# A change to a kernel

A Trainium2 kernel in Tile. Each change is traced through the code before it is run; then its result is given, and at the end why.

## The inputs

From the reference program:

~~~python
D_MODEL = 1024
BATCH = 1
SEQ = 256
DEPTH = 1
DEC_BATCH = 1
DEC_SEQ = 1024
PAST_LEN = 512
GRID_W = 64
D_BRANCH = 512
D_POOL = D_BRANCH
POOL_WINDOWS = (2, 4, 8, 16)
N_POOL_GROUPS = 4
POOL_GROUP = D_POOL // N_POOL_GROUPS
D_SGU = D_BRANCH
N_SGU_GROUPS = 4
SGU_GROUP = D_SGU // N_SGU_GROUPS
CHUNK = 128
D_MLSTM = D_BRANCH
N_MLSTM_HEADS = 4
HEAD_DIM = D_MLSTM // N_MLSTM_HEADS
MLSTM_CHUNK = 64
N_BRANCH = 3
D_FF = 4 * D_MODEL
EPS = 1e-6
IN_WIDTHS = (D_POOL, D_SGU, D_SGU, D_MLSTM, D_MLSTM, D_MLSTM, D_MLSTM, 4 * N_MLSTM_HEADS)
D_IN = D_POOL + 2 * D_SGU + 4 * D_MLSTM + 4 * N_MLSTM_HEADS + N_BRANCH * D_MODEL
kernel_name = "hybrid_pool_sgu_mlstm_diffusion_step"
_drawn_inputs = setup_inputs
def setup_inputs(seed: int = 0) -> dict:
    key = jax.random.key(seed)
    ks = jax.random.split(key, 25)
    f32 = jnp.float32
    H, Dh, D = N_MLSTM_HEADS, HEAD_DIM, D_MODEL
    def nrm(k, shape, s):
        return jax.random.normal(k, shape, f32) * s
    f_bias = 3.0 + 3.0 * jnp.linspace(0.0, 1.0, H, dtype=f32)
    b_i = nrm(ks[12], (DEPTH, 2 * H), 0.1)
    b_f = jnp.tile(f_bias, 2)[None, :] + nrm(ks[13], (DEPTH, 2 * H), 0.1)
    return {
        "x_prompt": nrm(ks[0], (BATCH, SEQ, D), 1.0),
        "x_sample": nrm(ks[1], (DEC_BATCH, DEC_SEQ, D), 1.0),
        "state_C": nrm(ks[2], (DEC_BATCH, DEPTH, 2, H, Dh, Dh), 0.1),
        "state_n": nrm(ks[3], (DEC_BATCH, DEPTH, 2, H, Dh), 0.1),
        "state_m": 1.0 + nrm(ks[4], (DEC_BATCH, DEPTH, 2, H), 0.5),
        "c": nrm(ks[5], (DEC_BATCH, D), 1.0),
        "c_ctx": nrm(ks[6], (D,), 1.0),
        "w_ada": nrm(ks[7], (DEPTH, D, 6 * D), 0.5 * D ** -0.5),
        "b_ada": nrm(ks[8], (DEPTH, 6 * D), 0.01),
        "g_norm1": 1.0 + nrm(ks[9], (DEPTH, D), 0.05),
        "g_norm2": 1.0 + nrm(ks[10], (DEPTH, D), 0.05),
        "w_in": nrm(ks[11], (DEPTH, D, D_IN), D ** -0.5),
        "b_gates": jnp.concatenate([b_i, b_f], axis=-1),
        "w_pool": nrm(ks[14], (DEPTH, N_POOL_GROUPS, POOL_GROUP, POOL_GROUP), POOL_GROUP ** -0.5),
        "pool_scale": 1.0 + nrm(ks[15], (DEPTH, D_POOL), 0.1),
        "g_sgu": 1.0 + nrm(ks[16], (DEPTH, D_SGU), 0.05),
        "w_sgu": nrm(ks[17], (DEPTH, N_SGU_GROUPS, CHUNK, CHUNK), CHUNK ** -0.5),
        "b_sgu": 1.0 + nrm(ks[18], (DEPTH, N_SGU_GROUPS, CHUNK), 0.1),
        "g_mlstm": 1.0 + nrm(ks[19], (DEPTH, D_MLSTM), 0.05),
        "w_branch": nrm(ks[20], (DEPTH, N_BRANCH, D_BRANCH, D), D_BRANCH ** -0.5),
        "w_out": nrm(ks[21], (DEPTH, D, D), D ** -0.5),
        "w_ff1": nrm(ks[22], (DEPTH, D, D_FF), D ** -0.5),
        "w_ff2": nrm(ks[23], (DEPTH, D_FF, D), D_FF ** -0.5),
        "g_final": 1.0 + nrm(ks[24], (D,), 0.05),
    }
def setup_inputs(seed=0):
    import zlib
    import numpy as np
    out = dict(_drawn_inputs(seed))
    spreads = {}
    factors = {'state_C': 5.62,
     'state_n': 8.0,
     'state_m': 8.0,
     'pool_scale': 3.369,
     'g_sgu': 5.996,
     'b_sgu': 3.218,
     'g_mlstm': 23.32,
     'g_norm2': 4.325}
    for name, (base, spread) in spreads.items():
        noise = np.random.default_rng([zlib.crc32(name.encode()), seed]).standard_normal(out[name].shape)
        drawn = base * np.exp(spread * noise) if base else spread * noise
        out[name] = __import__('jax').numpy.asarray(drawn.astype(out[name].dtype))
    for name, factor in factors.items():
        out[name] = (out[name] * factor).astype(out[name].dtype)
    return out
~~~

## The kernel

This version passes the check below. Parts that the changes do not touch are left out, as marked.

~~~python
from contextlib import ExitStack
import concourse.bass as bass
import concourse.tile as tile
from concourse import mybir
from concourse._compat import with_exitstack
F32 = mybir.dt.float32
F32R = mybir.dt.float32r
AF = mybir.ActivationFunctionType
ALU = mybir.AluOpType
PSUM = bass.MemoryType.PSUM
DRAM = bass.MemoryType.DRAM
P = 128
D = 1024
KT = D // P
NSAMP = 1024
T = 1280
NT = T // P
GROUPS = ((0, 512), (512, 512), (1024, 256))
H = 4
# ... lines 20 to 25 left out
NTMP, NRAW, NHL = 5, 2, 3
POOL_LO = (2, 5)
I_XP, I_SU, I_Q, I_K, I_V, I_O, I_BR = 0, 4, 8, 12, 16, 20, 24
C_COND, C_BA, C_G1, C_G2, C_PS, C_GS, C_GM, NCOLS = 0, 16, 32, 40, 48, 52, 56, 60
class Pinned:
    def __init__(self, tc, eng):
        self.tc, self.eng = tc, eng
    def __getattr__(self, op):
        def run(*args, **kw):
            return self.tc.keep_in_program_order(getattr(self.eng, op)(*args, **kw))
        return run
@with_exitstack
def hybrid_step(
    ctx: ExitStack,
    tc: tile.TileContext,
    xs, cols, consts, sel8, w_ada, b_ada, w_in, w_sv, w_gate, bg, m0, w_branch, w_out,
    w_ff1, w_ff2, w_pool, w_sgu, b_sgu, pcnt, state, gfin,
    y_out, st_out, m_out,
):
    nc = tc.nc
    engines = nc.vector, nc.scalar, nc.gpsimd, nc.tensor
    V, A, G, PE = engines
    SP = nc.sync
# ... lines 49 to 55 stand in the diff
    def slot(name, dt=F32R):
        return sp.tile([P, 512], dt, tag="s", name=name)
    def tmp(name, dt=F32):
        return tp.tile([P, 512], dt, tag="t", name=name)
    def ps_mm(name):
        return pp.tile([P, 512], F32, tag="mm", name=name, bufs=3)
    def ps_sd(name):
        return pp.tile([P, 512], F32, tag="sd", name=name, bufs=5)
    def small(shape, name, bufs=4):
        return cp.tile(shape, F32, tag=f"sm{shape[-1]}", name=name, bufs=bufs)
    def fetch_w(src, name):
        raw = wp.tile([P, 1024], F32, tag="raw", name=f"raw_{name}")
        SP.dma_start(raw, src)
        return raw
    def load_w(src, name, raw=None, eng=V):
        raw = fetch_w(src, name) if raw is None else raw
        hi = wp.tile([P, 1024], F32R, tag="hi", name=f"hi_{name}", bufs=NHL)
        lo = wp.tile([P, 1024], F32R, tag="lo", name=f"lo_{name}", bufs=NHL)
        A.copy(hi, raw)
        eng.tensor_tensor(lo, raw, hi.bitcast(F32), ALU.subtract)
        return hi, lo
    def split_pair(name):
        parts = []
        for g in (0, 1):
            hi, lo = slot(f"{name}h{g}"), slot(f"{name}l{g}")
# ... lines 81 to 84 left out
    def split_part(name, g):
        if g < 2:
            return slot(f"{name}h{g}"), slot(f"{name}l{g}")
        c = slot(f"{name}c")
        return c[:, 0:256], c[:, 256:512]
    def put_split(part, val):
        hi, lo = part
        V.tensor_copy(hi, val)
        V.tensor_tensor(lo, val, hi.bitcast(F32), ALU.subtract)
    def dense(ps, w, acts, g, ks=range(KT)):
        n = GROUPS[g][1]
        whi, wlo = w
        for k in ks:
            ahi, alo = acts[k][g]
            s = slice(k * P, (k + 1) * P)
            PE.matmul(ps[:, :n], whi[:, s], ahi, start=k == 0, stop=False)
            PE.matmul(ps[:, :n], whi[:, s], alo, start=False, stop=False)
            PE.matmul(ps[:, :n], wlo[:, s], ahi, start=False, stop=k == KT - 1)
    def rstd_of(ssq, n, name):
        r = small([P, 16], f"rs_{name}")
        V.tensor_scalar(r[:, :n], ssq, 1.0 / n_of[name[0]], EPS, ALU.mult, ALU.add)
# ... lines 106 to 109 left out
    shl = cp.tile([P, KT, 4], F32R, name="shl")
    z = cp.tile([P, 10 * D], F32, name="z")
    cp.tile([P, 24], F32, name="pad1")
    cst = cp.tile([P, 3 * P + 2], F32, name="cst")
    SP.dma_start(ccol, cols)
    SP.dma_start(cst, consts)
    ident = cst[:, 0:P]
    masks = (cst[:, P : 2 * P], cst[:, 2 * P : 3 * P])
    neghalf = cp.tile([P, 16], F32, name="neghalf")
    V.memset(neghalf, -0.5)
# ... lines 120 to 125 stand in the diff
    for i in range(4):
        SP.dma_start(xt[i], xs[i])
    def norm_rows(x, n, name):
        sq = small([P, 2], f"sq_{name}")
        for hf in (0, 1):
            junk = tmp(f"junk_{name}{hf}")
            A.activation(junk, x[:, hf * 512 : hf * 512 + 512], AF.Square, accum_out=sq[:, hf : hf + 1])
        s1 = small([P, 1], f"s1_{name}")
        V.tensor_tensor(s1, sq[:, 0:1], sq[:, 1:2], ALU.add)
        return rstd_of(s1, 1, name)
    def transpose_cols(src, g, k, name):
        ps = ps_sd(f"pt_{name}{g}_{k}")
        for i in range(GROUPS[g][1] // P):
            PE.transpose(ps[:, i * P : (i + 1) * P], src[i][:, k * P : (k + 1) * P], ident)
        return ps
    def modulate_cols(dst, ps, g, k, a, sh, name):
        n, j = GROUPS[g][1], 1 if g == 2 else 0
        val = tmp(f"val_{name}{g}_{k}")
        A.activation(val[:, :n], ps[:, :n], AF.Identity, bias=sh[:, k, j : j + 1], scale=a[:, k, j : j + 1])
        part = split_part(f"{name}{k}", g)
        put_split(part, val[:, :n])
# ... lines 147 to 162 left out
    scond = cp.tile([P, KT, 2], F32, name="scond")
# ... lines 164 to 173 left out
    uT = [[] for _ in range(KT)]
    mrows = [wp.tile([P, 1024], F32, tag=t, name=f"mrow_{t}", bufs=NHL) for t in ("hi", "lo")]
    pms, los = {}, []
    def mod_split(b, ks=range(KT), behind=2):
# ... lines 178 to 180 left out
        for k in ks:
# ... lines 182 to 186 left out
            while los and (k == KT - 1 or los[0][0] <= k - behind):
                k2, w2 = los.pop(0)
                PE.matmul(pm[0:4, :], sh0[:, k2, :], w2, start=False, stop=k2 == KT - 1)
    def mod_cols(b):
        half = b % 2
        kk = slice(half * 4, half * 4 + 4)
# ... lines 193 to 198 left out
        dst = sh1 if b < 2 else a1
# ... lines 200 to 202 left out
    V, A, G, PE = (Pinned(tc, e) for e in engines)
# ... lines 204 to 248 left out
    V, A, G, PE = engines
    wgh = wp.tile([P, KT, 100], F32R, tag="hi", name="wg_hi", bufs=NHL)
    wgl = wp.tile([P, KT, 100], F32R, tag="lo", name="wg_lo", bufs=NHL)
    for i in range(2):
        ks = slice(4 * i, 4 * i + 4)
# ... lines 254 to 257 left out
    for g in (1, 2):
        scale_rows(g)
        t0, n = GROUPS[g]
# ... lines 261 to 270 left out
    for g in range(3):
        t0, n = GROUPS[g]
        pg = ps_sd(f"pg{g}")
        for k in range(KT):
            ahi, alo = uT[k][g]
# ... lines 276 to 285 left out
    A.activation(z2, z2, AF.Exp, scale=-1.0)
# ... lines 287 to 299 left out
    for lo_, hi_, smp in ((0, NSAMP, True), (NSAMP, T, False)):
# ... lines 301 to 331 left out
    A.activation(z5, z3, AF.Exp, scale=-1.0)
# ... lines 333 to 335 left out
    for qi, src in enumerate((zi, z5, z4)):
        pc = ps_sd(f"pc{qi}")
# ... lines 338 to 343 left out
    dsel = tmp("dsel")[0:R36, 0:160].rearrange("p (q j c) -> p q j c", q=2, j=8)
    for qi, src in enumerate((dec, mprev)):
        V.tensor_tensor(
            dsel[:, qi], src.unsqueeze(1).to_broadcast([R36, 8, NT]),
            sel[0:36, :].unsqueeze(2).to_broadcast([R36, 8, NT]), ALU.mult)
    ones36 = tmp("ones36")[0:R36, 0:P]
    V.memset(ones36, 1.0)
    pd = ps_sd("pd")
# ... lines 352 to 356 left out
    for g in range(3):
        t0, n = GROUPS[g]
        r = slot(f"rhl{g}")
        V.memset(r.bitcast(F32), 0.0)
        V.tensor_copy(r[0:36, :n], z2[:, t0 : t0 + n])
        V.tensor_tensor(r[64:100, :n], z2[:, t0 : t0 + n], r[0:36, :n].bitcast(F32), ALU.subtract)
        rhl.append(r)
# ... lines 364 to 389 stand in the diff
            G.tensor_tensor(acc[j][0:1, :], acc[j][0:1, :], bt, ALU.add)
            G.dma_start(scr_mod[j : j + 1, b * 512 : (b + 1) * 512], acc[j][0:1, :])
    knat = z[:, 0:1280].rearrange("p (c t) -> p c t", t=P)
    vaug = z[:, 1280:2570].rearrange("p (c t) -> p c t", t=129)
    vs = z[:, 2570:5150].rearrange("p (c d t) -> p c d t", d=2, t=129)
    S = z[:, 5150:7730].rearrange("p (c d t) -> p c d t", d=2, t=129)
    so = z[:, 7730:9010]
    hn2 = [z[:, 9010 + i * 512 : 9522 + i * 512].rearrange("p (c t) -> p c t", t=P) for i in range(2)]
    def proj(idx, name, evict, eng=V):
        w, ps = begun.pop(name, (None, None))
        w = w or load_w(w_in[idx], name, eng=eng)
        for g in range(3):
            if ps is None or g > 0:
                ps = ps_mm(f"p_{name}{g}")
                dense(ps, w, uT, g)
            evict(g, ps)
    def head_proj(h):
        tiles = {}
        kq = slot(f"kq{h}", F32)
        for nm, idx, sc in (("k", I_K, float(P) ** -0.5), ("v", I_V, 1.0), ("q", I_Q, 1.0)):
            lst = tiles[nm] = []
# ... lines 411 to 420 left out
    def head(h, kT, vT, qT):
        for g in range(3):
            t0, n = GROUPS[g]
# ... lines 424 to 456 left out
        def ev_o(g, ps):
            t0, n = GROUPS[g]
            A.activation(so[:, t0 : t0 + n], ps[:, :n], AF.Sigmoid)
        ssq = small([P, 16], f"ssq{h}")
        for g in range(3):
            t0, n = GROUPS[g]
# ... lines 463 to 468 left out
            pw, qw = [], []
# ... lines 470 to 515 left out
            part = [tmp(f"yc{h}_{g}_{i}", F32R)[:, :n] for i in range(2)]
# ... lines 517 to 527 left out
    for q in range(2):
        wq = [load_w(w_sv[q, hf], f"sv{q}_{hf}", eng=G) for hf in range(2)]
        for i in range(NT):
# ... lines 531 to 534 left out
            for k in range(KT):
                whi, wlo = wq[k // 4]
# ... lines 537 to 544 left out
    V.reduce_sum(vs1, vsq, axis=mybir.AxisListType.X)
# ... lines 546 to 551 left out
    for gi, win in reversed(list(enumerate(POOL_WINDOWS))):
# ... lines 553 to 574 left out
        def winsum(src, dst, lo_, hi_, at, eng=V):
            w, left, right = 2, 1, 0
# ... lines 577 to 586 left out
            for a, b, l, r_ in reversed(need):
                eng.tensor_tensor(at(dst, a, b), at(src, a - l, b - l), at(src, a + r_, b + r_), ALU.add)
                src, dst = dst, src
            return src
        ca = winsum(A1, A2, 8, 72, lambda t, a, b: t[:, :, a:b], G)
        A.copy(B1[:, 8:24, :], ca[:, :, 8:72])
        rb_ = winsum(B1, B2, 8, 24, lambda t, a, b: t[:, a:b, :])
        V.tensor_tensor(
            rb_[:, 8:24, :], rb_[:, 8:24, :],
            pinv[:, 0:NSAMP].rearrange("p (r c) -> p r c", c=GRID_W), ALU.mult)
        ce = winsum(E1, E2, 8, 264, lambda t, a, b: t[:, a:b], G)
        G.tensor_tensor(ce[:, 8:264], ce[:, 8:264], pinv[:, NSAMP:], ALU.mult)
        for g in range(3):
            t0, n = GROUPS[g]
            if g < 2:
                src = rb_[:, 8 + g * 8 : 16 + g * 8, :].rearrange("p r c -> p (r c)")
            else:
                src = ce[:, 8:264]
            (G if g == 2 else V).tensor_tensor(xp[g][:, :n], src, xp[g][:, :n], ALU.subtract)
            ps = ps_sd(f"pp{gi}_{g}")
            PE.matmul(ps[:, :n], wpt[:, gi, :], xp[g][:, :n], start=True, stop=True)
            part = [tmp(f"ya{gi}_{g}_{i}", F32R)[:, :n] for i in range(2)]
            sc = ccol[:, C_PS + gi : C_PS + gi + 1]
            A.activation(part[0], ps[:, :n], AF.Copy, scale=sc)
# ... lines 611 to 621 stand in the diff
            t0, n = GROUPS[g]
            ncn = n // P
            ps = ps_sd(f"mx{ci}_{g}")
            for c in range(ncn):
                PE.matmul(
                    ps[:, c * P : (c + 1) * P], vn[t0 // P + c][:, ci * P : (ci + 1) * P], wst[:, ci, :],
                    start=True, stop=True)
            mt = tmp(f"mt{ci}_{g}")
            V.scalar_tensor_tensor(
# ... lines 631 to 680 stand in the diff
                    V.tensor_tensor(sg[:, :n], pb[:, :n], sg[:, :n], ALU.mult)
                    V.tensor_tensor(mg(d, g), mg(d, g), sg[:, :n], ALU.add)
    mT = [[] for _ in range(KT)]
    for g in range(3):
        for k in range(KT):
            part = split_part(f"m{k}", g)
            A.copy(part[0], mg(k, g))
            V.tensor_tensor(part[1], mg(k, g), part[0].bitcast(F32), ALU.subtract)
            mT[k].append(part)
    for i in range(NT):
        G.dma_start(xt[i], xs[i])
    def bcast_rows(off, name):
        tl = []
        for j in range(2):
            for hf in range(2):
                t = slot(f"{name}{j}{hf}", F32)
                G.dma_start(t, scr_mod[j : j + 1, off + hf * 512 : off + (hf + 1) * 512].partition_broadcast(P))
                tl.append(t)
        return tl
    gt1 = bcast_rows(0, "gt1")
    a2 = cp.tile([P, KT, 2], F32, name="a2")
    sh2 = cp.tile([P, KT, 2], F32, name="sh2")
    for j in range(2):
        G.dma_start(sh2[:, :, j], scr_mod[j, D : 2 * D].rearrange("(k p) -> p k", p=P))
        G.dma_start(a2[:, :, j], scr_mod[j, 2 * D : 3 * D].rearrange("(k p) -> p k", p=P))
    g2v = ccol[:, C_G2 : C_G2 + 8].unsqueeze(2).to_broadcast([P, 8, 2])
    V.scalar_tensor_tensor(a2, a2, 1.0, g2v, ALU.add, ALU.mult)
    raw2 = [[None] * KT for _ in range(2)]
# ... lines 709 to 715 stand in the diff
        V.reduce_sum(fs, fsq[:, tiles[0] : tiles[-1] + 1, :], axis=mybir.AxisListType.X)
        r = rstd_of(fs, len(tiles), f"f{g}")
        j = 1 if g == 2 else 0
        for qt in range(4):
# ... lines 720 to 726 stand in the diff
                    A.activation(v, xv, AF.Copy, scale=r[:, ii : ii + 1])
                else:
                    V.tensor_scalar(v, xv, r[:, ii : ii + 1], None, ALU.mult)
                xn.append(v)
            for kk in range(2):
                k = qt * 2 + kk
                ps = ps_sd(f"pt2{g}_{k}")
                for ii in range(n // P):
                    PE.transpose(ps[:, ii * P : (ii + 1) * P], xn[ii][:, kk * P : (kk + 1) * P], ident)
                if g == 2:
                    c = slot(f"u2{k}c")
                    u2c[k] = hi, lo = c[:, 0:256], c[:, 256:512]
                    A.activation(ps[:, :n], ps[:, :n], AF.Identity, bias=sh2[:, k, j : j + 1], scale=a2[:, k, j : j + 1])
                    V.tensor_copy(hi, ps[:, :n])
                    V.tensor_tensor(lo, ps[:, :n], hi.bitcast(F32), ALU.subtract)
                    continue
                rf = raw2[g][k] = slot(f"u2r{k}_{g}", F32)
                A.activation(rf, ps[:, :n], AF.Identity, bias=sh2[:, k, j : j + 1], scale=a2[:, k, j : j + 1])
                if g == 0 or k >= 4:
                    hi, lo = slot(f"u2h{k}_{g}"), slot(f"u2l{k}_{g}")
                    V.tensor_copy(hi, rf)
                    V.tensor_tensor(lo, rf, hi.bitcast(F32), ALU.subtract)
                    u2s[f"B{1 + k // 4}{1 + g}", k % 4] = hi, lo
# ... lines 750 to 762 stand in the diff
                    PE.matmul(ps[:, :256], mh[:, o : o + P], wlo[:, s], start=False, stop=k == KT - 1)
                gt = gt1[(2 if g == 2 else 0) + q // 2][:, (q % 2) * 256 : (q % 2) * 256 + 256]
                V.tensor_tensor(ps[:, :256], ps[:, :256], gt, ALU.mult)
                xq = xt[i][:, q * 256 : (q + 1) * 256]
                V.tensor_tensor(xq, xq, ps[:, :256], ALU.add)
# ... lines 768 to 899 stand in the diff
            A.dma_start(scr_h[fp][:, 0, :], a1)
            A.dma_start(scr_h[fp][:, 2, :], b1)
            A.dma_start(scr_h[fp][:, 3, :], b2)
            at = slice(fp % 4 * P, fp % 4 * P + P)
            A.dma_start(scr_c[0][fp // 4][:, :, at], self.hc.rearrange("p (q c) -> p q c", c=P))
            for s1, s2, s3, s4, x11, x12, x21, x22 in ((c1, c2, c3, c4, ca1, cb1, ca2, cb2), (x1, x2, a2_, x4, a1, b1, a2_, b2)):
                V.tensor_tensor(s1, x21, x22, ALU.add)
                V.tensor_tensor(s2, s1, x11, ALU.subtract)
                V.tensor_tensor(s3, x11, x21, ALU.subtract)
                V.tensor_tensor(s4, x12, s2, ALU.subtract)
            G.dma_start(scr_c[1][fp // 4][:, :, at], sc.rearrange("p (q c) -> p q c", c=P))
            for i, t in enumerate((x1, x2, a2_, x4)):
                G.dma_start(scr_s[fp][:, i, :], t)
    def second_sums(fp):
        q = [zs(16 + i) for i in range(4)]
        for r in range(2):
            SP.dma_start(zs(16 + 2 * r, 2), w_ff2[2 * fp + r])
        b11, b12, b21, b22 = q
        for out, x, y in ((b11, b12, b11), (b12, b22, b12), (b22, b22, b11), (b21, b22, b21)):
# ... lines 919 to 940 stand in the diff
    ctx.enter_context(pb)
    q2 = pb.enter_context(tc.tile_pool(name="q2", bufs=1, reuse_waits="tile"))
    p2 = pb.enter_context(tc.tile_pool(name="p2", bufs=8, space=PSUM, reuse_waits="tile"))
    gt2 = []
    for j in range(2):
        for hf in range(2):
            t = q2.tile([P, 512], F32, name=f"gt2{j}{hf}")
            G.dma_start(t, scr_mod[j : j + 1, 3 * D + hf * 512 : 3 * D + (hf + 1) * 512].partition_broadcast(P))
            gt2.append(t)
    gf = [q2.tile([P, 512], F32, name=f"gf{hf}") for hf in range(2)]
    for hf in range(2):
        G.dma_start(gf[hf], gfin[0:1, hf * 512 : hf * 512 + 512].partition_broadcast(P))
    R1, R2 = (0, 1, 2, 3, 8), (4, 5, 6, 7, 9)
    acc = {nm: [q2.tile([P, 512], F32, name=f"acc{nm}{j}") for j in range(5)] for nm in "UW"}
    PRODUCTS = {
        1: (scr_h, 0, 0, (0, 0)), 2: (scr_h, 2, 0, (1, 0)), 3: (scr_s, 3, 1, (1, 1)), 4: (scr_h, 3, 0, 2),
        5: (scr_s, 0, 1, 0), 6: (scr_s, 1, 1, 3), 7: (scr_s, 2, 1, 1),
    }
    FREE = (0, 2, 16, 18, 12, 14, 4, 6, 8, 10)
    def split2(raw, room):
        hi, lo = room("h"), room("l")
        A.copy(hi, raw)
        V.tensor_tensor(lo, raw, hi.bitcast(F32), ALU.subtract)
        return hi, lo
# ... lines 965 to 972 stand in the diff
                return (first4 if fp < 1 else six)(f"r{i}_{fp}{x}")
            return q2.tile([P, 512], F32R, tag=f"r{x}", name=f"r{i}_{fp}{x}", bufs=NFP)
        return split2(raw, room)
    def left(src, i, fp):
        raw = zs(FREE[fp] + 1) if n_ == 0 and fp < len(FREE) else first4(f"l{i}_{fp}r", F32)
        SP.dma_start(raw, src)
        def room(x):
            if n_ == 0 and fp < 3:
                return (first4, six, ring)[fp](f"l{i}_{fp}{x}")
            return (six if x == "h" else ring)(f"l{i}_{fp}{x}")
        return split2(raw, room)
    def left_context(part, at, i, j):
        raw = tmp2(f"c{i}_{j}r")
        SP.dma_start(raw, scr_c[part][j][:, at, :])
        return split2(raw, lambda x: q2.tile([P, 512], F32R, tag=f"c{x}", name=f"c{i}_{j}{x}", bufs=4))
    def gated_add(t, tok, hf):
        gt = gt2[(2 if tok >= 8 else 0) + hf]
        xs_ = xt[tok][:, hf * 512 : hf * 512 + 512]
        V.tensor_tensor(t, t, gt, ALU.mult)
# ... lines 992 to 1003 left out
        A.activation(x0, x0, AF.Copy, scale=r)
# ... lines 1005 to 1038 left out
    for n_, i in enumerate((1, 2, 6, 7, 4, 5, 3)):
        scr, at, part, cols_ = PRODUCTS[i]
# ... lines 1041 to 1052 left out
        for fp in range(NFP):
            src = scr_t[fp][:, cols_, :] if isinstance(cols_, int) else w_ff2[2 * fp + cols_[0], :, cols_[1] * 512 : cols_[1] * 512 + 512]
# ... lines 1055 to 1140 left out
def kernel(**inputs):
# ... lines 1142 to 1147 left out
    for name in _INS:
        arrays[f"in_{name}"] = a[name]
        args.append(nc.dram_tensor(f"in_{name}", a[name].shape, mybir.dt.from_np(a[name].dtype), kind="ExternalInput").ap())
    for shape, name in _OUTS:
        args.append(nc.dram_tensor(f"out_{name}", shape, F32, kind="ExternalOutput").ap())
# ... lines 1153 to 1161 left out
~~~

## The check

Each version is built for the chip and then run in the instruction-level simulator with its race detector on. The run must end, and the outputs must be finite and agree with the reference within bounds. A version can fail by a data race, a semaphore race, a deadlock, NaN or inf, wrong values, a read of memory that it has not written, or a refusal by the build. The simulator fills memory that was never written with NaN and refuses most reads of bytes that still belong to an earlier tile. Tile gives a tile its slot at its first write; tiles of one tag take their slots in the order in which the code first writes them, while other ready work may be reordered; a deadlock over slots is found when the kernel is built.

## Change 1, to the kernel above

~~~diff
--- before.py
+++ after.py
@@ -49,7 +49,7 @@
     cp = ctx.enter_context(tc.tile_pool(name="cp", bufs=1))
     dp = ctx.enter_context(tc.tile_pool(name="dp", bufs=1, space=DRAM))
     pa, pw = ExitStack(), ExitStack()
-    sp = pa.enter_context(tc.tile_pool(name="sp", bufs=60))
+    sp = pa.enter_context(tc.tile_pool(name="sp", bufs=59))
     wp = pw.enter_context(tc.tile_pool(name="wp", bufs=NRAW))
     tp = pw.enter_context(tc.tile_pool(name="tp", bufs=NTMP))
     pp = pa.enter_context(tc.tile_pool(name="pp", bufs=3, space=PSUM))
@@ -120,6 +120,7 @@
     a1 = cp.tile([P, KT, 2], F32, name="a1")
     sh1 = cp.tile([P, KT, 2], F32, name="sh1")
     scr_ya = dp.tile([2, H, P, T], F32, name="scr_ya")
+    scr_yb = dp.tile([2, H, P, T], F32, name="scr_yb")
     scr_yc = dp.tile([2, H, P, T], F32, name="scr_yc")
     scr_mod = dp.tile([2, 4 * D], F32, name="scr_mod")
     xt = [z[:, i * D : (i + 1) * D] for i in range(NT)]
@@ -364,26 +365,20 @@
     selr = cp.tile([100, 8], F32R, name="selr")
     V.tensor_copy(selr, sel)
     macc = []
-    def mod_piece(i):
-        b, kk = i // 4, i % 4
-        if kk == 0:
-            macc[:] = [tmp(f"acc{b}_{j}") for j in range(2)]
+    def mod_piece(i, raw):
+        b, k = i // 8, i % 8
+        if k == 0:
+            macc[:] = [tmp2(f"acc{b}_{j}") for j in range(2)]
         acc = macc
-        wa = wp.tile([P, 2, 512], F32, tag="raw", name=f"wb{b}_{kk}")
-        SP.dma_start(
-            wa, w_ada[kk * 2 * P : (kk + 1) * 2 * P, 2048 + b * 512 : 2048 + (b + 1) * 512]
-            .rearrange("(k p) c -> p k c", p=P))
-        for k2 in range(2):
-            k = kk * 2 + k2
-            for j in range(2):
-                if k == 0:
-                    V.tensor_scalar(acc[j], wa[:, k2, :], scond[:, k, j : j + 1], None, ALU.mult)
-                else:
-                    V.scalar_tensor_tensor(
-                        acc[j], wa[:, k2, :], scond[:, k, j : j + 1], acc[j], ALU.mult, ALU.add)
-        if kk < 3:
+        SP.dma_start(raw, w_ada[k * P : (k + 1) * P, 2048 + b * 512 : 2048 + (b + 1) * 512])
+        for j in range(2):
+            if k == 0:
+                V.tensor_scalar(acc[j], raw, scond[:, k, j : j + 1], None, ALU.mult)
+            else:
+                V.scalar_tensor_tensor(acc[j], raw, scond[:, k, j : j + 1], acc[j], ALU.mult, ALU.add)
+        if k < 7:
             return
-        bt = tmp(f"bt{b}")[0:1, :]
+        bt = tmp2(f"bt{b}")[0:1, :]
         G.dma_start(bt, b_ada[0:1, 2048 + b * 512 : 2048 + (b + 1) * 512])
         for j in range(2):
             G.partition_all_reduce(acc[j], acc[j], P, bass.bass_isa.ReduceOp.add)
@@ -611,11 +606,33 @@
             V.scalar_tensor_tensor(part[1], ps[:, :n], sc, part[0].bitcast(F32), ALU.mult, ALU.subtract)
             for i in range(2):
                 A.dma_start(scr_ya[i, gi, :, t0 : t0 + n], part[i].bitcast(F32))
+    def zs(i, n=1):
+        return z[:, i * 512 : (i + n) * 512]
+    SUMS = {"T1": "B11", "T3": "B12", "T2": "B22", "T4": "B21"}
+    def quarter_sums(raw):
+        for kk in range(4):
+            b11, b21, b12, b22 = raw["B11"][kk], raw["B21"][kk], raw["B12"][kk], raw["B22"][kk]
+            if raw is u_raw:
+                for t, k, g in ((b11, kk, 0), (b12, kk, 1), (b22, kk + 4, 1), (b21, kk + 4, 0)):
+                    hi, lo = uT[k][g]
+                    V.tensor_tensor(t, hi.bitcast(F32), lo.bitcast(F32), ALU.add)
+            for out, x, y in ((b11, b12, b11), (b12, b22, b12), (b22, b22, b11), (b21, b22, b21)):
+                V.tensor_tensor(out, x, y, ALU.subtract)
+    def split_sum(dst, raw, nm):
+        for kk in range(4):
+            t = raw[SUMS[nm]][kk]
+            if nm == "T2" and kk < 3:
+                hi, lo = (six(f"t2{i}{kk}") for i in "hl")
+            else:
+                hi, lo = slot(f"{nm}h{kk}"), slot(f"{nm}l{kk}")
+            A.copy(hi, t)
+            V.tensor_tensor(lo, t, hi.bitcast(F32), ALU.subtract)
+            dst[nm, kk] = hi, lo
+    u_raw = {nm: [zs(i + kk) for kk in range(4)] for nm, i in (("B21", 0), ("B22", 4), ("B12", 8), ("B11", 12))}
     wst = z[:, 9216:9728].rearrange("p (g c) -> p g c", c=P)
     bst = z[:, 9728:10240].rearrange("p (g c) -> p g c", c=P)
     SP.dma_start(wst, w_sgu)
     SP.dma_start(bst, b_sgu.partition_broadcast(P))
-    ys = []
     for ci in range(4):
         mix = []
         for g in range(3):
@@ -631,50 +648,185 @@
                 chunks(mt[:, :n]), chunks(ps[:, :n]), ccol[:, C_GS + ci : C_GS + ci + 1],
                 bst[:, ci, :].unsqueeze(1).to_broadcast([P, ncn, P]), ALU.mult, ALU.add)
             mix.append(mt)
-        parts = []
         def ev_su(g, ps):
-            n = GROUPS[g][1]
+            t0, n = GROUPS[g]
             V.tensor_tensor(mix[g][:, :n], mix[g][:, :n], ps[:, :n], ALU.mult)
             part = split_part(f"yb{ci}", g)
             put_split(part, mix[g][:, :n])
-            parts.append(part)
+            for i in range(2):
+                A.dma_start(scr_yb[i, ci, :, t0 : t0 + n], part[i].bitcast(F32))
         proj(I_SU + ci, f"su{ci}", ev_su)
-        ys.append(parts)
+        if ci == 0:
+            quarter_sums(u_raw)
+    pw.close()
+    edge = ctx.enter_context(tc.tile_pool(name="edge", bufs=1, side="right"))
+    edge.tile([P, 120], F32, name="pad2")
+    q1 = ctx.enter_context(tc.tile_pool(name="q1", bufs=1, side="right", reuse_waits="tile"))
+    def first4(name, dt=F32R):
+        return q1.tile([P, 512], dt, tag="e", name=name, bufs=4)
+    def six(name):
+        return q1.tile([P, 512], F32R, tag="th", name=name, bufs=6)
+    def ring(name, dt=F32R):
+        return q1.tile([P, 512], dt, tag="w", name=name, bufs=6)
+    def tmp2(name, dt=F32):
+        return q1.tile([P, 512], dt, tag="s", name=name, bufs=6)
+    def split(raw, name, room=ring):
+        hi, lo = room(f"{name}h"), room(f"{name}l")
+        A.copy(hi, raw)
+        V.tensor_tensor(lo, raw, hi.bitcast(F32), ALU.subtract)
+        return hi, lo
+    def load_half(src, name):
+        raw = first4(f"raw_{name}", F32)
+        SP.dma_start(raw, src)
+        hi, lo = six(f"hi_{name}"), ring(f"lo_{name}")
+        A.copy(hi, raw)
+        V.tensor_tensor(lo, raw, hi.bitcast(F32), ALU.subtract)
+        return hi, lo
+    def product(ps, w, right, ks=range(4), first=True, end=True):
+        whi, wlo = w
+        for k in ks:
+            s = slice(k % 4 * P, k % 4 * P + P)
+            ahi, alo = right(k)
+            PE.matmul(ps, whi[:, s], ahi, start=first and k == ks[0], stop=False)
+            PE.matmul(ps, whi[:, s], alo, start=False, stop=False)
+            PE.matmul(ps, wlo[:, s], ahi, start=False, stop=end and k == ks[-1])
+    class Pair:
+        def __init__(self, name, n, weights, raw, quad, right, context, eng):
+            self.name, self.n, self.right_, self.uc, self.eng = name, n, right, context, eng
+            self.a1, self.a2, self.b1, self.b2 = (zs(quad + i) for i in range(4))
+            self.rooms = {0: (first4,) * 4, 1: (ring, ring, ring, first4)}.get(n, (first4, first4, ring, ring))
+            self.raw = []
+            for f in range(2):
+                r = zs(raw + 2 * f, 2)
+                SP.dma_start(r, weights[f])
+                self.raw += [r[:, 0:512], r[:, 512:1024]]
+        def prod(self, w, nm):
+            ps = ps_sd(f"f{nm}_{self.name}")
+            product(ps, w, lambda k: self.right_[nm, k])
+            return ps
+        def context(self, f, w, half, first):
+            o = self.pc[:, f * 256 : f * 256 + 256]
+            product(o, w, lambda k: self.uc[k], range(half * 4, half * 4 + 4), first=first, end=not first)
+            if not first:
+                self.context_done(self.hc[:, f * 256 : f * 256 + 256], o)
+        def begin(self):
+            a11, a12, a21, a22 = self.raw
+            self.w11 = split(a11, f"a11_{self.name}", self.rooms[0])
+            ps = self.prod(self.w11, "B11")
+            A.copy(self.a1, ps)
+            A.copy(self.a2, ps)
+            self.w12 = split(a12, f"a12_{self.name}", self.rooms[1])
+            ps = self.prod(self.w12, "B21")
+            V.tensor_tensor(self.a1, self.a1, ps, ALU.add)
+            self.done(self.a1)
+        def contexts(self):
+            a11, a12, a21, a22 = self.raw
+            self.pc = ps_mm(f"fc{self.name}")
+            self.hc = tmp2(f"hc{self.name}")
+            self.context(0, self.w11, 0, True)
+            self.context(0, self.w12, 1, False)
+            self.context(1, split(a21, f"a21_{self.name}", self.rooms[2]), 0, True)
+            self.w22 = split(a22, f"a22_{self.name}", self.rooms[3])
+            self.context(1, self.w22, 1, False)
+        def rest(self):
+            a11, a12, a21, a22 = self.raw
+            for out, x, y, op in (
+                (a22, a21, a22, ALU.add), (a21, a11, a21, ALU.subtract), (a11, a22, a11, ALU.subtract),
+                (a12, a12, a11, ALU.subtract),
+            ):
+                self.eng.tensor_tensor(out, x, y, op)
+            ps = self.prod(self.w22, "T4")
+            A.copy(self.b2, ps)
+            ps = self.prod(split(a11, f"s2_{self.name}"), "T2")
+            V.tensor_tensor(self.a2, self.a2, ps, ALU.add)
+            ps = self.prod(split(a21, f"s3_{self.name}"), "T3")
+            V.tensor_tensor(self.b1, self.a2, ps, ALU.add)
+            ps = self.prod(split(a22, f"s1_{self.name}"), "T1")
+            V.tensor_tensor(self.a2, self.a2, ps, ALU.add)
+            V.tensor_tensor(self.b2, self.b1, self.b2, ALU.subtract)
+            V.tensor_tensor(self.b1, self.b1, ps, ALU.add)
+            self.done(self.b2)
+            self.done(self.b1)
+            self.b1, self.b2 = self.b2, self.b1
+            ps = self.prod(split(a12, f"s4_{self.name}"), "B22")
+            V.tensor_tensor(self.a2, self.a2, ps, ALU.add)
+            self.done(self.a2)
+    ORDER = (1, 0, 2)
+    scr_g = [[dp.tile([P, T], F32, name=f"scr_g{r}_{d}") for d in range(KT)] for r in range(3)]
+    class GatePair(Pair):
+        def done(self, t):
+            A.activation(t, t, AF.Sigmoid)
+        def context_done(self, t, ps):
+            A.activation(t, ps, AF.Sigmoid)
+        def store(self, r, d):
+            for f, (t1, t2) in enumerate(((self.a1, self.a2), (self.b1, self.b2))):
+                dst = scr_g[r][d + f]
+                A.dma_start(dst[:, 0:512], t1)
+                A.dma_start(dst[:, 512:1024], t2)
+                A.dma_start(dst[:, 1024:1280], self.hc[:, f * 256 : f * 256 + 256])
+    us = {}
+    for kk in range(4):
+        us["B11", kk], us["B21", kk], us["B22", kk] = uT[kk][0], uT[kk + 4][0], uT[kk + 4][1]
+    NGP = 3 * KT // 2
+    gates = {}
+    def gate_pair(n):
+        r, d = ORDER[n // 4], n % 4 * 2
+        i = I_BR + r * KT + d
+        odd = n % 2
+        gates[n] = GatePair(
+            f"g{n}", n, (w_in[i], w_in[i + 1]), 8 if odd else 16, 4 if odd else 0, us, [uT[k][2] for k in range(KT)], G)
+    split_sum(us, u_raw, "T4")
+    split_sum(us, u_raw, "T3")
+    gate_pair(0)
+    gates[0].begin()
+    split_sum(us, u_raw, "T2")
+    gate_pair(1)
+    gates[1].begin()
+    split_sum(us, u_raw, "T1")
+    for n in (0, 1):
+        gates[n].contexts()
+    piece = 0
+    for n in range(NGP):
+        if n not in gates:
+            gate_pair(n)
+            gates[n].begin()
+            gates[n].contexts()
+        gates[n].rest()
+        gates[n].store(ORDER[n // 4], n % 4 * 2)
+        del gates[n]
+        while n > 0 and piece < 64 and piece < 6 * n:
+            mod_piece(piece, zs(12 + piece % 4))
+            piece += 1
     zoff = (0, 4096, 8192)
     def mg(d, g):
         n = GROUPS[g][1]
         return z[:, zoff[g] + d * n : zoff[g] + (d + 1) * n]
-    for ri, r in enumerate((1, 0, 2)):
-        if ri > 0:
-            scr = scr_ya if r == 0 else scr_yc
-            ys = [[] for _ in range(4)]
+    for ri, r in enumerate(ORDER):
+        scr = (scr_ya, scr_yb, scr_yc)[r]
+        ys = [[] for _ in range(4)]
+        for g in range(3):
+            for kc in range(4):
+                t0, n = GROUPS[g]
+                part = split_part(f"y{r}_{kc}", g)
+                for i in range(2):
+                    SP.dma_start(part[i].bitcast(F32), scr[i, kc, :, t0 : t0 + n])
+                ys[kc].append(part)
+        for d in range(KT):
+            if d % 2 == 0:
+                wb = [load_half(w_branch[r, d // 2][:, i * 512 : i * 512 + 512], f"wb{r}_{d}_{i}") for i in range(2)]
             for g in range(3):
-                for kc in range(4):
-                    t0, n = GROUPS[g]
-                    part = split_part(f"y{r}_{kc}", g)
-                    for i in range(2):
-                        SP.dma_start(part[i].bitcast(F32), scr[i, kc, :, t0 : t0 + n])
-                    ys[kc].append(part)
-        for d in range(KT):
-            w = load_w(w_in[I_BR + r * KT + d], f"br{r}_{d}")
-            if d % 2 == 0:
-                wb = load_w(w_branch[r, d // 2], f"wb{r}_{d}")
-            for g in range(3):
-                n = GROUPS[g][1]
-                ps = ps_mm(f"br{r}_{d}_{g}")
-                dense(ps, w, uT, g)
-                sg = tmp(f"sg{r}_{d}_{g}")
-                A.activation(sg[:, :n], ps[:, :n], AF.Sigmoid)
+                t0, n = GROUPS[g]
+                sg = slot(f"sg{r}_{d}_{g}", F32)
+                SP.dma_start(sg[:, :n], scr_g[r][d][:, t0 : t0 + n])
                 pb = ps_sd(f"pb{r}_{d}_{g}")
                 for kc in range(4):
                     yh, yl = ys[kc][g]
-                    s = slice(kc * 256 + (d % 2) * P, kc * 256 + (d % 2) * P + P)
-                    PE.matmul(pb[:, :n], wb[0][:, s], yh, start=kc == 0, stop=False)
-                    PE.matmul(pb[:, :n], wb[0][:, s], yl, start=False, stop=False)
-                    PE.matmul(pb[:, :n], wb[1][:, s], yh, start=False, stop=kc == 3)
-                unit = (ri * KT + d) * 3 + g
-                if unit < 64 and unit % 8 < 4:
-                    mod_piece(unit // 8 * 4 + unit % 8)
+                    whi, wlo = wb[kc // 2]
+                    o = kc % 2 * 256 + (d % 2) * P
+                    s = slice(o, o + P)
+                    PE.matmul(pb[:, :n], whi[:, s], yh, start=kc == 0, stop=False)
+                    PE.matmul(pb[:, :n], whi[:, s], yl, start=False, stop=False)
+                    PE.matmul(pb[:, :n], wlo[:, s], yh, start=False, stop=kc == 3)
                 if ri == 0:
                     V.tensor_tensor(mg(d, g), pb[:, :n], sg[:, :n], ALU.mult)
                 else:
@@ -709,7 +861,7 @@
     u2s, u2c = {}, [None] * KT
     scr_x = [dp.tile([P, D], F32, name=f"scr_x{i}") for i in range(NT)]
     fsq = cp.tile([P, NT, 4], F32, name="fsq")
-    def modulate_ff(g, room=tmp):
+    def modulate_ff(g):
         t0, n = GROUPS[g]
         tiles = range(t0 // P, (t0 + n) // P)
         fs = small([P, 4], f"fs{g}")[:, : len(tiles)]
@@ -720,7 +872,7 @@
             xn = []
             for ii, i in enumerate(tiles):
                 if ii % 2 == 0:
-                    t = room(f"xn{i}_{qt}")
+                    t = tmp2(f"xn{i}_{qt}")
                 v = t[:, (ii % 2) * 256 : (ii % 2) * 256 + 256]
                 xv = xt[i][:, qt * 256 : (qt + 1) * 256]
                 if ii % 2 == 0:
@@ -750,13 +902,13 @@
     def project_out(g):
         t0, n = GROUPS[g]
         for q in range(4):
-            wq = [load_w(w_out[q, hf], f"wo{g}{q}_{hf}") for hf in range(2)]
+            wq = [load_half(w_out[q, i // 2][:, i % 2 * 512 : i % 2 * 512 + 512], f"wo{g}{q}_{i}") for i in range(4)]
             for i in range(t0 // P, (t0 + n) // P):
                 o = i * P - t0
                 ps = ps_mm(f"po{q}_{i}")
                 for k in range(KT):
-                    whi, wlo = wq[k // 4]
-                    s = slice((k % 4) * 256, (k % 4 + 1) * 256)
+                    whi, wlo = wq[k // 2]
+                    s = slice((k % 2) * 256, (k % 2 + 1) * 256)
                     mh, ml = mT[k][g]
                     PE.matmul(ps[:, :256], mh[:, o : o + P], whi[:, s], start=k == 0, stop=False)
                     PE.matmul(ps[:, :256], ml[:, o : o + P], whi[:, s], start=False, stop=False)
@@ -768,132 +920,29 @@
                 A.activation(ps[:, 256:512], xq, AF.Square, accum_out=fsq[:, i, q : q + 1])
                 if q == 3:
                     SP.dma_start(scr_x[i], xt[i])
-    ROWS_OF = {"T1": (0, 0), "T3": (1, 0), "T2": (1, 4), "T4": (0, 4)}
-    def row_sums():
-        for kk in range(4):
-            b11, b21, b12, b22 = raw2[0][kk], raw2[0][kk + 4], raw2[1][kk], raw2[1][kk + 4]
-            for out, x, y in ((b11, b12, b11), (b12, b22, b12), (b22, b22, b11), (b21, b22, b21)):
-                V.tensor_tensor(out, x, y, ALU.subtract)
-    def split_sum(nm):
-        g, o = ROWS_OF[nm]
-        for kk in range(4):
-            if nm == "T2" and kk < 3:
-                hi, lo = (six(f"t2{i}{kk}") for i in "hl")
-            else:
-                hi, lo = slot(f"{nm}h{kk}"), slot(f"{nm}l{kk}")
-            A.copy(hi, raw2[g][kk + o])
-            V.tensor_tensor(lo, raw2[g][kk + o], hi.bitcast(F32), ALU.subtract)
-            u2s[nm, kk] = hi, lo
     project_out(0)
     modulate_ff(0)
     project_out(1)
     modulate_ff(1)
-    row_sums()
-    split_sum("T4")
+    quarters = (("B11", 0, 0), ("B21", 0, 4), ("B12", 1, 0), ("B22", 1, 4))
+    raw2q = {nm: raw2[g][o : o + 4] for nm, g, o in quarters}
+    quarter_sums(raw2q)
+    split_sum(u2s, raw2q, "T4")
     project_out(2)
-    pw.close()
-    edge = ctx.enter_context(tc.tile_pool(name="edge", bufs=1, side="right"))
-    edge.tile([P, 120], F32, name="pad2")
-    q1 = ctx.enter_context(tc.tile_pool(name="q1", bufs=1, side="right", reuse_waits="tile"))
     NFP = NFF // 2
     scr_h = [dp.tile([P, 4, 512], F32, name=f"scr_h{fp}") for fp in range(NFP)]
     scr_c = [[dp.tile([P, 4, 512], F32, name=f"scr_c{i}{j}") for j in range(NFP // 4)] for i in range(2)]
     scr_s = [dp.tile([P, 4, 512], F32, name=f"scr_s{fp}") for fp in range(NFP)]
     scr_t = [dp.tile([P, 4, 512], F32, name=f"scr_t{fp}") for fp in range(NFP)]
-    def first4(name, dt=F32R):
-        return q1.tile([P, 512], dt, tag="e", name=name, bufs=4)
-    def six(name):
-        return q1.tile([P, 512], F32R, tag="th", name=name, bufs=6)
-    def ring(name, dt=F32R):
-        return q1.tile([P, 512], dt, tag="w", name=name, bufs=5)
-    def tmp2(name, dt=F32):
-        return q1.tile([P, 512], dt, tag="s", name=name, bufs=6)
-    def zs(i, n=1):
-        return z[:, i * 512 : (i + n) * 512]
-    def split(raw, name, room=ring):
-        hi, lo = room(f"{name}h"), room(f"{name}l")
-        A.copy(hi, raw)
-        V.tensor_tensor(lo, raw, hi.bitcast(F32), ALU.subtract)
-        return hi, lo
-    def product(ps, w, right, ks=range(4), first=True, end=True):
-        whi, wlo = w
-        for k in ks:
-            s = slice(k % 4 * P, k % 4 * P + P)
-            ahi, alo = right(k)
-            PE.matmul(ps, whi[:, s], ahi, start=first and k == ks[0], stop=False)
-            PE.matmul(ps, whi[:, s], alo, start=False, stop=False)
-            PE.matmul(ps, wlo[:, s], ahi, start=False, stop=end and k == ks[-1])
-    class Pair:
-        def __init__(self, fp):
-            self.fp = fp
-            self.a1, self.a2, self.b1, self.b2 = (zs((8 if fp % 2 else 12) + i) for i in range(4))
-            self.rooms = {0: (first4,) * 4, 1: (ring, ring, ring, first4)}.get(fp, (first4, first4, ring, ring))
-            self.raw = []
-            for f in range(2):
-                r = zs(4 * (fp % 2) + 2 * f, 2)
-                SP.dma_start(r, w_ff1[2 * fp + f])
-                self.raw += [r[:, 0:512], r[:, 512:1024]]
-        def prod(self, w, nm):
-            ps = ps_sd(f"f{nm}_{self.fp}")
-            product(ps, w, lambda k: u2s[nm, k])
-            return ps
-        def squared_relu(self, t):
+    class FeedPair(Pair):
+        def done(self, t):
             A.activation(t, t, AF.Relu)
             A.activation(t, t, AF.Square)
-        def context(self, f, w, half, first):
-            o = self.pc[:, f * 256 : f * 256 + 256]
-            product(o, w, lambda k: u2c[k], range(half * 4, half * 4 + 4), first=first, end=not first)
-            if not first:
-                t = self.hc[:, f * 256 : f * 256 + 256]
-                A.activation(t, o, AF.Relu)
-                A.activation(t, t, AF.Square)
-        def begin(self):
-            a11, a12, a21, a22 = self.raw
-            fp = self.fp
-            self.w11 = split(a11, f"a11_{fp}", self.rooms[0])
-            ps = self.prod(self.w11, "B11")
-            A.copy(self.a1, ps)
-            A.copy(self.a2, ps)
-            self.w12 = split(a12, f"a12_{fp}", self.rooms[1])
-            ps = self.prod(self.w12, "B21")
-            V.tensor_tensor(self.a1, self.a1, ps, ALU.add)
-            self.squared_relu(self.a1)
-        def contexts(self):
-            a11, a12, a21, a22 = self.raw
-            fp = self.fp
-            self.pc = ps_mm(f"fc{fp}")
-            self.hc = tmp2(f"hc{fp}")
-            self.context(0, self.w11, 0, True)
-            self.context(0, self.w12, 1, False)
-            self.context(1, split(a21, f"a21_{fp}", self.rooms[2]), 0, True)
-            self.w22 = split(a22, f"a22_{fp}", self.rooms[3])
-            self.context(1, self.w22, 1, False)
-        def rest(self):
-            fp = self.fp
-            a11, a12, a21, a22 = self.raw
-            for out, x, y, op in (
-                (a22, a21, a22, ALU.add), (a21, a11, a21, ALU.subtract), (a11, a22, a11, ALU.subtract),
-                (a12, a12, a11, ALU.subtract),
-            ):
-                V.tensor_tensor(out, x, y, op)
-            ps = self.prod(self.w22, "T4")
-            A.copy(self.b2, ps)
-            ps = self.prod(split(a11, f"s2_{fp}"), "T2")
-            V.tensor_tensor(self.a2, self.a2, ps, ALU.add)
-            ps = self.prod(split(a21, f"s3_{fp}"), "T3")
-            V.tensor_tensor(self.b1, self.a2, ps, ALU.add)
-            ps = self.prod(split(a22, f"s1_{fp}"), "T1")
-            V.tensor_tensor(self.a2, self.a2, ps, ALU.add)
-            V.tensor_tensor(self.b2, self.b1, self.b2, ALU.subtract)
-            V.tensor_tensor(self.b1, self.b1, ps, ALU.add)
-            self.squared_relu(self.b2)
-            self.squared_relu(self.b1)
-            self.b1, self.b2 = self.b2, self.b1
-            ps = self.prod(split(a12, f"s4_{fp}"), "B22")
-            V.tensor_tensor(self.a2, self.a2, ps, ALU.add)
-            self.squared_relu(self.a2)
+        def context_done(self, t, ps):
+            A.activation(t, ps, AF.Relu)
+            A.activation(t, t, AF.Square)
         def sums(self):
-            fp, a1, a2_, b1, b2 = self.fp, self.a1, self.a2, self.b1, self.b2
+            fp, a1, a2_, b1, b2 = self.n, self.a1, self.a2, self.b1, self.b2
             ca1, ca2, cb1, cb2 = (self.hc[:, i * P : (i + 1) * P] for i in range(4))
             x1, x2, x4, sc = (tmp2(f"x{i}_{fp}") for i in (1, 2, 4, "c"))
             c1, c2, c3, c4 = (sc[:, i * P : (i + 1) * P] for i in range(4))
@@ -919,22 +968,26 @@
             G.tensor_tensor(out, x, y, ALU.subtract)
         G.dma_start(scr_t[fp], zs(16, 4).rearrange("p (q c) -> p q c", c=512))
     pairs = {}
+    def feed_pair(fp):
+        odd = fp % 2
+        pairs[fp] = FeedPair(
+            f"{fp}", fp, (w_ff1[2 * fp], w_ff1[2 * fp + 1]), 4 if odd else 0, 8 if odd else 12, u2s, u2c, V)
     for fp in (0, 1):
-        pairs[fp] = Pair(fp)
+        feed_pair(fp)
         pairs[fp].begin()
-    modulate_ff(2, tmp2)
+    modulate_ff(2)
     for nm in ("T3", "T2", "T1"):
-        split_sum(nm)
+        split_sum(u2s, raw2q, nm)
     for fp in (0, 1):
         pairs[fp].contexts()
     for fp in range(NFP):
-        pr = pairs.pop(fp, None)
-        if pr is None:
-            pr = Pair(fp)
-            pr.begin()
-            pr.contexts()
-        pr.rest()
-        pr.sums()
+        if fp not in pairs:
+            feed_pair(fp)
+            pairs[fp].begin()
+            pairs[fp].contexts()
+        pairs[fp].rest()
+        pairs[fp].sums()
+        del pairs[fp]
         second_sums(fp)
     pa.close()
     pb = ExitStack()
@@ -965,8 +1018,10 @@
     def right(src, i, fp):
         if n_ == 0 and fp < len(FREE):
             raw = zs(FREE[fp])
+        elif fp % 2:
+            raw = tmp2(f"r{i}_{fp}r")
         else:
-            raw = q2.tile([P, 512], F32, tag="raw", name=f"r{i}_{fp}r", bufs=4)
+            raw = q2.tile([P, 512], F32, tag="raw", name=f"r{i}_{fp}r", bufs=2)
         SP.dma_start(raw, src)
         def room(x):
             if n_ == 0 and fp < 3:
~~~

### Trace

1. Hunks, in order.
 - `sp` goes from 60 to 59 slots of 2 KiB.
 - `scr_yb` is added in DRAM.
 - `mod_piece` takes a raw z slot, runs one 128-row block per call, and uses `tmp2`.
 - `zs`, `quarter_sums`, `split_sum` and `u_raw` (z slots 0..15) are added. The SGU output goes to `scr_yb`.
 - `pw.close()` and pools `edge`, `q1` move before the gates. Tags are e=4, th=6, w=6 (was 5), s=6.
 - Class `Pair` becomes general. `GatePair` computes the branch gates into `scr_g`, and the branch loop reloads them through `sg`.
 - `project_out` uses `load_half`; `modulate_ff` uses `tmp2`.
 - `FeedPair` replaces the old `Pair`. In the last phase odd right operands stage in `tmp2`, and q2 tag raw goes from 4 to 2.

2. Space. Old late phase: sp 60 x 2048 = 122880 B, q1 (4+6+5+6) x 2048 = 43008 B, pad 480 B, in all 166368 B. New: 59 x 2048 = 120832 B, q1 22 x 2048 = 45056 B, pad 480 B, in all 166368 B. Before `pw.close()` the sum drops by 2048 B. In the last phase sp's 2 KiB is gone, q1 grew by 2 KiB and q2 lost 4 KiB. The largest sum is no larger than in the passing version.

3. Is z free when `if ci == 0: quarter_sums(u_raw)` writes slots 0..15? `wst` and `bst` are slots 18 and 19, outside it. The pool loop has ended in program order, and Tile orders the overwrite of z behind its readers. `vn` is still read at ci=1..3, and its allocation is left out. If it lay in slots 0..15 the values would be wrong.

4. Can `vn` be in sp? uT holds 8 x 5 = 40 slots and ten `vn` tiles 10. The old code kept 20 SGU parts, 70 in sum, which looks impossible with 60. But at ci=2 the evictions may wait while the `su` matmuls fill three mm banks and the ci=3 `mx` matmuls fill three of five sd banks. Those are the last readers of `vn`, so its slots return. The old code therefore does not force `vn` into z. The new demand is 40 + 10 + 5 = 55 of 59. The place stays open, since the line is not printed.

5. Sums. The tuple gives B11 := B12-B11, B12 := B22-B12, B22 := B22-B11(new), B21 := B22(new)-B21. `SUMS` names T1, T3, T2, T4 as the old `ROWS_OF` did: (0,0), (1,0), (1,4), (0,4). The u_raw fill pairs b12 with `uT[kk][1]` and b22 with `uT[kk+4][1]`, which agrees with the later `us["B22"]`.

6. sp slots for the gates. `uT[kk][1]` for kk 0..3 is last read by `quarter_sums`, so 8 slots return and 32 stay. T4 takes 8, T3 8, T2 2 (six more in th), T1 8: 32 + 26 = 58 of 59.

7. z during the gates. T4 is split out of slots 0..3 before `gates[0].begin()` writes its quad there; its raw is 16..19, free after the SGU. T3 leaves 8..11 and T2 leaves 4..7 before `gate_pair(1)` (raw 8..11, quad 4..7). T1 is split from 12..15 before `mod_piece(piece, zs(12 + piece % 4))`. Pair n=2 reuses 0..3 and 16..19 after pair 0's reads and its stores, which Tile tracks.

8. Do the q1 tags cycle without deadlock? Pair 0 begins with 4 e tiles, pair 1 with 4 w tiles. `contexts` of pair 0 uses w11, then w12, before a21 and a22 need rooms; both w11's and w12's e tiles have had their last reader. Pair 1: a21 takes w tiles 5 and 6, and a22 takes the e tiles that pair 0's a21 left. Pair 0's `w22` keeps two until T4. `rest` of pair 0 takes w tiles that pair 1's w11/w12 freed. From n=2 on, w11 and w12 take e, and w22 takes w. Tag s: hc one or two, acc two, bt one, at most five of six.

9. mod pieces. n=1 runs 0..5, n=2 6..11, n=10 reaches 60, n=11 ends at 64. b runs 0..7 and k 0..7; the last columns are 5632..6143 of 6144, and `scr_mod` columns end at 4096. All precede `bcast_rows`, and the accumulators persist in `macc` across pairs.

10. Algebra and PSUM. After `rest`, b2 holds U+T3-T4 = C21 and b1 holds C22, then they are swapped. `store` writes a1, a2 to feature d and b1, b2 to d+1 at columns 0 and 512, hc at 1024, so the read `scr_g[r][d][:, t0:t0+n]` finds each byte written. The two context groups in one mm bank run one after the other. The Trainium skill's PSUM page says `first_mm` clears bits, not data, so the finished f=0 half survives. G never touches PSUM.

11. Branch. Half i holds kc 2i and 2i+1; `o = kc % 2 * 256 + (d % 2) * P` indexes 512 columns rightly. In `project_out`, `wq[k // 2]` with `(k % 2) * 256` agrees with the four halves. th takes 4 of 6, w 4 of 6. T2's six th tiles return after the last gate product. sp carries at most 40 ys slots plus rotating `sg` here.

12. sp in the feed phase with 59. Before T4: mT g2 8, raw2 16, u2s 24, gt1 2 still needed (the first two are done) = 50; T4 adds 8 and frees its raws one by one, under 59. Later: 24 + T4 8 + raws 12 + u2c 8 = 52. T3 leaves 56, T2 54 (three kk in th), T1 peaks at 54 + 8 - 3 = 59. Exactly enough, since each raw returns after its own split.

13. Last phase. Odd `right` raws go to tag s and are read by `split2` at once, so they free without a later tile. FREE slots are unchanged. The head phase with 59 slots rests on left-out lines: uT 40 and rhl 3 leave 16.

14. Weighing. No printed line leads to a fault. The riskiest accesses are the z writes at ci=0, whose safety hangs on `vn` lying in sp, and the loss of one sp slot, closed at its tightest by the count of 59 in step 12. The forecast is a pass; if it fails, wrong values from an overwritten `vn` or a slot deadlock are likeliest.

Verdict before the run: it passes the check (chance of passing: 70 in 100).

### Result

The version passed the check. It also gave the right result on a Trainium2 chip.

## Why change 1 passed

A near version deadlocked:

~~~text
DeadlockException: Deadlock detected!
Tile T1l3_11752 (needed by I-11754, InstTensorTensor from kernel.py::629) is waiting for a slot of tag 's' of pool 'sp' (bufs=58); all of that tag's slots are held by T1h0_11739, T1h1_11743, T1h2_11747, T1h3_11751, T1l0_11740, T1l1_11744, T1l2_11748, T2h3_11735, T2l3_11736, T3h0_11707, T3h1_11711, T3h2_11715, T3h3_11719, T3l0_11708, T3l1_11712, T3l2_11716, T3l3_11720, T4h0_11158, T4h1_11162, T4h2_11166, T4h3_11170, T4l0_11159, T4l1_11163, T4l2_11167, T4l3_11171, u20c_11645, u21c_11652, u22c_11662, u23c_11669, u24c_11679, u25c_11686, u26c_11696, u27c_11703, u2h0_0_10394, u2h1_0_10405, u2h2_0_10 [cut]
[cut]
~~~

From that version to this one:

~~~diff
--- before.py
+++ after.py
@@ -50,5 +50,5 @@
     dp = ctx.enter_context(tc.tile_pool(name="dp", bufs=1, space=DRAM))
     pa, pw = ExitStack(), ExitStack()
-    sp = pa.enter_context(tc.tile_pool(name="sp", bufs=58))
+    sp = pa.enter_context(tc.tile_pool(name="sp", bufs=59))
     wp = pw.enter_context(tc.tile_pool(name="wp", bufs=NRAW))
     tp = pw.enter_context(tc.tile_pool(name="tp", bufs=NTMP))
@@ -668,5 +668,5 @@
         return q1.tile([P, 512], F32R, tag="th", name=name, bufs=6)
     def ring(name, dt=F32R):
-        return q1.tile([P, 512], dt, tag="w", name=name, bufs=7)
+        return q1.tile([P, 512], dt, tag="w", name=name, bufs=6)
     def tmp2(name, dt=F32):
         return q1.tile([P, 512], dt, tag="s", name=name, bufs=6)
@@ -778,8 +778,9 @@
     split_sum(us, u_raw, "T4")
     split_sum(us, u_raw, "T3")
-    for n in (0, 1):
-        gate_pair(n)
-        gates[n].begin()
+    gate_pair(0)
+    gates[0].begin()
     split_sum(us, u_raw, "T2")
+    gate_pair(1)
+    gates[1].begin()
     split_sum(us, u_raw, "T1")
     for n in (0, 1):
~~~

The tightest place is the feed phase's `split_sum(u2s, raw2q, nm)` on `sp`. Live are 24 `u2h`/`u2l` tiles, 8 `u2c`, 8 T4, 8 T3 and 2 T2 (six more sit in `th`). T1 then adds 8. When `T1l3` is first written, seven T1 tiles are held, and raw `B11` tile 3 must stay because that same subtract reads it: 24+8+8+8+2+7+1 = 58 held, and one more is needed. `bufs=59` supplies it.

The near version had `bufs=58`. Its message names `T1l3` waiting in `sp`, with T1h0 to h3, T1l0 to l2, `T2h3`, `T2l3`, T3, T4 and `u2c` as holders. The list is cut, so the raw tile and the rest of the 24 are counted from the code. The rule comes from message and code: a tile needs a free slot at its first write, and a slot whose reader is the waiting instruction cannot free while that instruction waits.

The near version also called `gate_pair(1)` before `split_sum(us, u_raw, "T2")`. Pair 1's quad is `zs(4)` to `zs(7)`, the source of T2, and its `begin`, also called before that split, writes the first two, so wrong values were likely (not run). The passing order splits T2 first.

The trace in hindsight. The forecast was right. Step 12 decided it: its peak "54 + 8 - 3 = 59" is what the message confirms, as 58 held plus `T1l3`. A statement without effect on the forecast is false: step 6 says that `uT[kk][1]` for kk 0..3 is last read by `quarter_sums`. That call comes at ci=0, and `proj` for ci=1..3 still passes `uT` to `dense`, which reads every k for each g. Those 8 slots return only after the last SGU projection, which still comes before the gate phase's T4 split in the code, so the count of 58 stands. Recounted: step 2 gives 166368 B on both sides, step 6 gives 32 + 26 = 58 in the gate phase, and step 9 ends at 64 pieces. Step 7 found the order that matters in z: T2 leaves 4..7 before pair 1 writes there. Steps 3 and 4 rested on the unseen allocation of `vn`, and step 13 on left-out head lines. The pass settles both doubts: `vn` is not spoiled by `quarter_sums`, and 59 slots suffice for the head.

To carry over. When a pool loses a slot, count the live tiles at the last write of its fullest phase, including the source that the waiting instruction itself reads. When scratch is reused for loads, check that each old content is split out before the load is issued in program order.
